# A change to a kernel

A Trainium2 kernel in Tile for eight cores. Each change is traced through the code before it is run; then its result is given, and at the end why.

## The inputs

From the reference program:

~~~python
D_MODEL = 1024
BATCH = 1
SEQ = 512
DEPTH = 2
D_MIX = 1024
MLA_HEADS = 8
QK_NOPE = 64
QK_ROPE = 32
QK_HEAD = QK_NOPE + QK_ROPE
V_HEAD = 64
Q_LORA = 384
KV_LORA = 256
MLA_WIDTH = MLA_HEADS * V_HEAD
ROPE_THETA = 10000.0
Q_BLOCK = 128
POOL_WINDOWS = (2, 4, 8, 16)
POOL_GROUPS = len(POOL_WINDOWS)
POOL_WIDTH = D_MIX - MLA_WIDTH
POOL_GROUP_DIM = POOL_WIDTH // POOL_GROUPS
D_IN = Q_LORA + KV_LORA + QK_ROPE + POOL_WIDTH
D_FF = 2816
EPS = 1e-6
kernel_name = "hybrid_mla_pool_macaron_encoder"
_drawn_inputs = setup_float32
def setup_float32(seed: int = 0) -> dict:
    key = jax.random.key(0)
    ks = jax.random.split(key, 20)
    f32 = jnp.float32
    def w(k, shape, fan_in):
        return jax.random.normal(k, shape, f32) * (fan_in ** -0.5)
    def gain(k, shape):
        return 1.0 + 0.02 * jax.random.normal(k, shape, f32)
    return {
        "x": jax.random.normal(ks[0], (BATCH, SEQ, D_MODEL), f32),
        "ffn1_norm": gain(ks[1], (DEPTH, D_MODEL)),
        "ffn1_w_gu": w(ks[2], (DEPTH, D_MODEL, 2 * D_FF), D_MODEL),
        "ffn1_w_down": w(ks[3], (DEPTH, D_FF, D_MODEL), D_FF),
        "mix_norm": gain(ks[4], (DEPTH, D_MODEL)),
        "w_in": w(ks[5], (DEPTH, D_MODEL, D_IN), D_MODEL),
        "q_lat_norm": gain(ks[6], (DEPTH, Q_LORA)),
        "kv_lat_norm": gain(ks[7], (DEPTH, KV_LORA)),
        "w_uq": w(ks[8], (DEPTH, Q_LORA, MLA_HEADS * QK_HEAD), Q_LORA),
        "w_uk": w(ks[9], (DEPTH, KV_LORA, MLA_HEADS * QK_NOPE), KV_LORA),
        "w_uv": w(ks[10], (DEPTH, KV_LORA, MLA_HEADS * V_HEAD), KV_LORA),
        "q_norm": gain(ks[11], (DEPTH, QK_HEAD)),
        "k_norm": gain(ks[12], (DEPTH, QK_HEAD)),
        "w_pool": w(ks[13], (DEPTH, POOL_GROUPS, POOL_GROUP_DIM, POOL_GROUP_DIM), POOL_GROUP_DIM),
        "pool_scale": gain(ks[14], (DEPTH, POOL_WIDTH)),
        "w_out": w(ks[15], (DEPTH, D_MIX, D_MODEL), D_MIX),
        "ffn2_norm": gain(ks[16], (DEPTH, D_MODEL)),
        "ffn2_w_gu": w(ks[17], (DEPTH, D_MODEL, 2 * D_FF), D_MODEL),
        "ffn2_w_down": w(ks[18], (DEPTH, D_FF, D_MODEL), D_FF),
    }
def setup_float32(seed=0):
    import zlib
    import numpy as np
    out = dict(_drawn_inputs(seed))
    spreads = {}
    factors = {'ffn1_norm': 4.879,
     'mix_norm': 3.926,
     'q_lat_norm': 8.0,
     'kv_lat_norm': 8.0,
     'q_norm': 8.0,
     'k_norm': 8.0,
     'pool_scale': 4.023,
     'ffn2_norm': 6.246}
    for name, (base, spread) in spreads.items():
        noise = np.random.default_rng([zlib.crc32(name.encode()), seed]).standard_normal(out[name].shape)
        drawn = base * np.exp(spread * noise) if base else spread * noise
        out[name] = __import__('jax').numpy.asarray(drawn.astype(out[name].dtype))
    for name, factor in factors.items():
        out[name] = (out[name] * factor).astype(out[name].dtype)
    return out
def setup_inputs():
    return {k: jnp.asarray(v).astype(jnp.bfloat16) for k, v in setup_float32(0).items()}
~~~

## The kernel

This version passes the check below. Parts that the changes do not touch are left out, as marked.

~~~python
import numpy as np
import ml_dtypes
import concourse.bass as bass
from concourse import mybir
ALL = ("core_a", "core_b", "hbm")
BF = mybir.dt.bfloat16
F32 = mybir.dt.float32
F16 = mybir.dt.float16
I32 = mybir.dt.int32
ACT = mybir.ActivationFunctionType
ALU = mybir.AluOpType
AX = mybir.AxisListType
GROUPS = [list(range(8))]
EPS = 1e-6
HID = 352
LAT = {"P": 0.2, "V": 0.13, "S": 0.2}
# ... lines 17 to 33 left out
def _band_table():
    out = np.zeros((8, 128, 5, 128), np.float32)
    for core in range(8):
# ... lines 37 to 39 left out
        for i in range(512):
            lo, hi = max(i - left, 0), min(i + right + 1, 512)
            full[lo:hi, i] = 1.0 / (hi - lo)
# ... lines 43 to 46 left out
class Ev:
    def __init__(self):
        self.t = None
class Sched:
    def __init__(self):
        self.free = {"P": 0.0, "V": 0.0, "S": 0.0}
        self.threads = []
        self.n = 0
    def spawn(self, gen, t, prio=0):
        ev = Ev()
        self.n += 1
        self._next({"gen": gen, "prio": prio, "n": self.n, "ev": ev}, t, None)
        return ev
    def _next(self, th, t, eng):
        self.now = t + LAT.get(eng, 0.0)
        try:
            th["req"] = th["gen"].send(eng)
        except StopIteration:
            th["ev"].t = self.now
            return
        if isinstance(th["req"], tuple):
            th["req"], th["sp"] = {th["req"][0]: th["req"][1]}, th["req"][2] if len(th["req"]) > 2 else 0
        else:
            th["sp"] = 0
        same = eng == "P" and isinstance(th["req"], dict) and "P" in th["req"]
        th["t"] = t if same else self.now
        self.threads.append(th)
    def run(self):
        while self.threads:
            best = None
            for th in self.threads:
                r = th["req"]
                if isinstance(r, Ev):
                    if r.t is None:
                        continue
                    key = (max(th["t"], r.t), -1, 0, th["n"])
                    eng = None
                elif isinstance(r, float):
                    key, eng = (th["t"] + r, -1, 0, th["n"]), None
                else:
                    eng = min(r, key=lambda e: max(th["t"], self.free[e]) + r[e])
                    key = (max(th["t"], self.free[eng]), th["sp"], th["prio"], th["n"])
                if best is None or key < best[0]:
                    best = (key, th, eng)
            key, th, eng = best
            self.threads.remove(th)
            if eng is None:
                self._next(th, key[0], None)
            else:
                end = key[0] + th["req"][eng]
                self.free[eng] = end
                self._next(th, end, eng)
def kernel(tc, ins, outs):
    nc = tc.nc
    v, s, pe, sp = nc.vector, nc.scalar, nc.tensor, nc.sync
    out = outs[0]
    ident_d = nc.inline_tensor(np.eye(128).astype(ml_dtypes.bfloat16), name="ident_tab")
    rope_d = nc.inline_tensor(_rope_table(), name="rope_tab")
    band_d = nc.inline_tensor(_band_table(), name="band_tab")
    sc = Sched()
    with (
        tc.sbuf_pool(name="const", bufs=1) as cp,
        tc.sbuf_pool(name="wts", bufs=1) as wp,
        tc.sbuf_pool(name="act", bufs=2) as ap,
        tc.sbuf_pool(name="st", bufs=2) as stp,
        tc.psum_pool(name="ps", bufs=1) as pp,
    ):
        def bank(tag, dtype=F32, shape=None):
# ... lines 115 to 137 stand in the diff
        wdn = [wp.tile([128, 3, 1024], BF, name=f"wdn{i}") for i in range(3)]
        for w in wgu:
            nc.gpsimd.memset(w[:, :, :, HID:384], 0.0)
        def load_gu(f):
            l, key = f // 2, ("ffn1", "ffn2")[f % 2]
            src = ins[key + "_w_gu"][l].rearrange("(c p) n -> p c n", p=128)
            for cc in range(4):
                for h in range(2):
                    sp.dma_start(
                        out=wgu[f % 3][:, cc * 2 : cc * 2 + 2, h, 0:HID],
                        in_=src[:, cc * 2 : cc * 2 + 2, bass.ds(pid * HID + h * 2816, HID)],
                    )
        def load_dn(f):
            l, key = f // 2, ("ffn1", "ffn2")[f % 2]
            dsrc = ins[key + "_w_down"][l]
            for t in range(2):
                sp.dma_start(out=wdn[f % 3][:, t, :], in_=dsrc[t * 128 : t * 128 + 128, :])
            sp.dma_start(out=wdn[f % 3][0:96, 2, :], in_=dsrc[256:352, :])
        rope = cp.tile([128, 4, 64], F32, name="rope")
        band = cp.tile([128, 5, 128], BF, name="band")
        mixw = [{}, {}]
        def load_mix(l):
            m = mixw[l]
            m["uqb"] = wp.tile([128, 3, 96], BF, name=f"wuqb{l}")
            sp.dma_start(out=m["uqb"][:], in_=ins["w_uq"][l].rearrange("(t p) n -> p t n", p=128))
            m["ukvb"] = wp.tile([128, 2, 128], BF, name=f"wukvb{l}")
            sp.dma_start(out=m["ukvb"][:, :, 0:64], in_=ins["w_uk"][l].rearrange("(t p) n -> p t n", p=128))
            sp.dma_start(out=m["ukvb"][:, :, 64:128], in_=ins["w_uv"][l].rearrange("(t p) n -> p t n", p=128))
            m["latg"] = wp.tile([128, 5], BF, name=f"latg{l}")
            sp.dma_start(out=m["latg"][:, 0:3], in_=ins["q_lat_norm"][l].rearrange("(t p) -> p t", p=128))
            sp.dma_start(out=m["latg"][:, 3:5], in_=ins["kv_lat_norm"][l].rearrange("(t p) -> p t", p=128))
            m["qkb"] = wp.tile([128, 2, 96], BF, name=f"qkgb{l}")
            sp.dma_start(out=m["qkb"][:, 0, :], in_=ins["q_norm"][l].partition_broadcast(128))
            sp.dma_start(out=m["qkb"][:, 1, :], in_=ins["k_norm"][l].partition_broadcast(128))
            m["pool"] = wp.tile([128, 64], BF, name=f"wpool{l}")
            sp.dma_start(out=m["pool"][:], in_=ins["w_pool"][l, 0])
            m["psb"] = wp.tile([128, 1], BF, name=f"psb{l}")
            sp.dma_start(out=m["psb"][64:128, :], in_=ins["pool_scale"][l].unsqueeze(1))
            m["out"] = wp.tile([128, 1024], BF, name=f"wout{l}")
            sp.dma_start(out=m["out"][0:64, :], in_=ins["w_out"][l, bass.ds(pid * 64, 64), :])
# ... lines 178 to 191 stand in the diff
        load_mix(0)
        load_gu(1)
        load_dn(1)
        load_gu(2)
        load_dn(2)
        load_mix(1)
        def prep_mix(l):
            m = mixw[l]
            E = lambda dv, ds: {"V": dv, "S": ds}
            def ev(e, dst, src, scale=None):
                if e == "S":
                    s.activation(dst, src, ACT.Copy, scale=1.0 if scale is None else scale)
                elif scale is None:
                    v.tensor_copy(dst, src)
                else:
                    v.tensor_scalar(dst, src, scale, None, ALU.mult)
            lg = wp.tile([128, 5], F32, name=f"latgf{l}")
            ev((yield E(0.07, 0.2)), lg[:], m["latg"][:])
            m["uq"] = wp.tile([128, 3, 128], F16, name=f"wuq{l}")
            m["ukv"] = wp.tile([128, 2, 128], F16, name=f"wukv{l}")
            for t in range(3):
                ev((yield E(0.15, 0.2)), m["uq"][:, t, 0:96], m["uqb"][:, t, :], lg[:, t : t + 1])
            for t in range(2):
                ev((yield E(0.15, 0.2)), m["ukv"][:, t, :], m["ukvb"][:, t, :], lg[:, 3 + t : 4 + t])
            ev((yield E(0.1, 0.2)), m["uq"][:, :, 96:112], m["uq"][:, :, 80:96])
            ev((yield E(0.1, 0.2)), m["uq"][:, :, 112:128], m["uq"][:, :, 64:80])
            m["ps"] = wp.tile([128, 1], F32, name=f"pscale{l}")
            ev((yield E(0.07, 0.2)), m["ps"][64:128, :], m["psb"][64:128, :])
            g = wp.tile([128, 2, 96], F32, name=f"qkg{l}")
            ev((yield E(0.15, 0.2)), g[:, 0, :], m["qkb"][:, 0, :], 1.0 / 16)
            ev((yield E(0.15, 0.2)), g[:, 1, :], m["qkb"][:, 1, :], float(np.sqrt(96.0)))
            tab = wp.tile([128, 4, 256], F32, name=f"qktab{l}")
            for i, o_pe, o_n in ((0, 64, 0), (1, 128, 192)):
                bc = lambda a, b: g[:, i, a:b].unsqueeze(1).to_broadcast([128, 4, b - a])
                yield ("V", 0.35)
                v.tensor_copy(tab[:, :, o_n : o_n + 64], bc(0, 64))
                yield ("V", 0.25)
                v.tensor_tensor(tab[:, :, o_pe : o_pe + 32], rope[:, :, 0:32], bc(64, 96), ALU.mult)
                yield ("V", 0.15)
                v.tensor_tensor(tab[:, :, o_pe + 32 : o_pe + 48], rope[:, :, 32:48], bc(80, 96), ALU.mult)
                yield ("V", 0.15)
                v.tensor_tensor(tab[:, :, o_pe + 48 : o_pe + 64], rope[:, :, 48:64], bc(64, 80), ALU.mult)
            m["tab"] = tab
        def rsqrt(val, n, o):
            y = stp.tile([128, n], I32, tag=f"rs0_{n}", bufs=4, name="rs0")
            yield ("V", 0.08)
            v.tensor_scalar(y[:], val.bitcast(I32), -0.5, float(0x5F1FFFF9), ALU.mult, ALU.add)
            y = y[:].bitcast(F32)
            for it, (k0, k1) in enumerate(((-0.703952253, 0.703952253 * 2.38924456), (-0.5, 1.5))):
                a = stp.tile([128, n], F32, tag=f"rsa_{n}", bufs=4, name="rsa")
                b = stp.tile([128, n], F32, tag=f"rsb_{n}", bufs=4, name="rsb")
                y1 = stp.tile([128, n], F32, tag=f"rsy_{n}_{it}", bufs=4, name="rsy")
                yield ("V", 0.08)
                v.tensor_tensor(a[:], y, y, ALU.mult)
                yield ("V", 0.08)
                v.scalar_tensor_tensor(b[:], a[:], k0, val, ALU.mult, ALU.mult)
                yield ("V", 0.08)
                v.scalar_tensor_tensor(y1[:], b[:], k1, y, ALU.add, ALU.mult)
                y = y1[:]
            o[0] = y
        def broadcast(dst, src, stream, **pat):
            with tc.collective(replica_groups=GROUPS, shared_outs=[dst], sems=1, stream=stream) as cc:
                (sem,) = cc.sems
                inc = cc.remote_dma_broadcast_einops(dst, src, remote_sem=sem, **pat)
                cc.wait_inc(sem, inc, acquire=[dst])
        def copy(e, dst, src, **kw):
            if e == "S":
                s.activation(dst, src, ACT.Copy, **kw)
            else:
                v.tensor_copy(dst, src)
        xT, xa = {}, {}
        def norm_gather(j, kind, l):
            x = xT[j]
            sq = ap.tile([128, 8, 16], BF, tag=f"sq{j}", bufs=1, name="sq")
            yield ("S", 0.2)
            s.activation(sq[:], x[:], ACT.Square)
            xg = ap.tile([128, 8, 16], F32, tag=f"xg{j}", bufs=1, name="xg")
            g = gains[:, kind, l, :].unsqueeze(2).to_broadcast([128, 8, 16])
            def gained():
                yield gready
                yield ("V", 0.2)
                v.tensor_tensor(xg[:], x[:], g, ALU.mult)
            sc.spawn(gained(), sc.now - 0.15, -1)
            ps = bank(f"a{j}", F32, [128, 16])
            yield ("P", 0.25, -2)
            for c in range(8):
                pe.matmul(ps[:], lhsT=ones[:], rhs=sq[:, c, :], start=(c == 0), stop=(c == 7))
            val = stp.tile([128, 16], F32, tag="val", bufs=4, name="val")
            yield ("V", 0.08)
            v.tensor_scalar(val[:], ps[:], 1.0 / 1024, EPS, ALU.mult, ALU.add)
            o = [None]
            yield from rsqrt(val[:], 16, o)
            xn = ap.tile([128, 8, 16], F16, tag=f"xn{j}", bufs=2, name="xn")
            yield ("V", 0.2)
# ... lines 286 to 294 stand in the diff
                e = yield (eng or {"S": 0.48, "V": 0.6})
                src = ps[:].rearrange("p c (S r) -> p S c r", r=16)
                copy(e, part[:, :, hf * 4 : hf * 4 + 4, :], src)
            for hf in range(2):
                ps = bank(("a", "b")[hf] + str(j), F32, [128, 4, 128])
                yield ("P", dur * 4, pr)
                for c in range(4):
                    mm(ps[:, c, :], hf * 4 + c)
                evs.append(sc.spawn(evac(ps, hf, None), sc.now))
            yield evs[0]
            yield evs[1]
# ... lines 306 to 324 stand in the diff
            w, x = wgu[f % 3], xa[j]
            gp, up = bank(f"a{j}", F32, [128, 3, 128]), bank(f"b{j}", F32, [128, 3, 128])
            th = ap.tile([128, 3, 128], F32, tag="th", bufs=3, name="th")
            sg = ap.tile([128, 3, 128], F32, tag="sg", bufs=3, name="sg")
            h = ap.tile([128, 3, 128], F16, tag=f"h{j}", bufs=1, name="h")
            def silu(t0, t1):
                n = t1 - t0
                yield ("S", 0.05 + 0.105 * n)
                s.activation(th[:, t0:t1], gp[:, t0:t1], ACT.Tanh, scale=0.5)
                yield ("V", 0.06 + 0.135 * n)
                v.scalar_tensor_tensor(sg[:, t0:t1], th[:, t0:t1], 1.0, gp[:, t0:t1], ALU.add, ALU.mult)
                yield ("V", 0.06 + 0.135 * n)
                v.scalar_tensor_tensor(h[:, t0:t1], sg[:, t0:t1], 1.0 / 32, up[:, t0:t1], ALU.mult, ALU.mult)
            evs = []
            for t in range(3):
                for hh, ps in ((0, gp), (1, up)):
                    yield ("P", 0.53, pr)
                    for c in range(8):
# ... lines 343 to 349 stand in the diff
                if t == 1:
                    evs.append(sc.spawn(silu(0, 2), sc.now))
                if t == 2:
                    evs.append(sc.spawn(silu(2, 3), sc.now))
            yield evs[0]
            yield evs[1]
            if j == 1 and f % 2 == 0:
                pgo[f // 2].t = sc.now
            def mm(ps, c):
                for t in range(3):
                    k = 128 if t < 2 else 96
                    pe.matmul(
                        ps,
                        lhsT=wdn[f % 3][0:k, t, c * 128 : c * 128 + 128],
                        rhs=h[0:k, t, :],
# ... lines 365 to 371 stand in the diff
            d = {"front": [Ev() for _ in range(4)], "prow_ev": [Ev() for _ in range(4)]}
            d["prow"] = wp.tile([128, 4, 128], F16, name=f"prow{l}")
            d["qT"] = wp.tile([128, 4, 128], F16, name=f"qT{l}")
            d["kT"] = wp.tile([128, 4, 128], F16, name=f"kT{l}")
            d["vb"] = wp.tile([128, 4, 66], F16, name=f"vb{l}")
            d["qk"] = wp.tile([128, 4, 2, 97], F16, name=f"qk{l}")
            nc.gpsimd.memset(d["kT"][96:97, :, :], -1.0)
            nc.gpsimd.memset(d["vb"][:, :, 64:65], 1.0)
# ... lines 380 to 433 stand in the diff
            tq = ap.tile([128, 256], F32, tag="tq", bufs=4, name="tq")
            def sumsq(col, lo, hi):
                junk = ap.tile([128, 96], BF, tag="junk", bufs=4, name="junk")
                yield ("S", 0.25)
                s.activation(junk[:, 0 : hi - lo], ph[:, lo:hi], ACT.Square, accum_out=ss[:, col : col + 1])
            def gainrope():
                yield ("V", 0.34)
                v.tensor_tensor(tq[:], ph[:, 0:256], m["tab"][:, j, :], ALU.mult)
                pv = tq[:, 64:192].rearrange("p (a b) -> p a b", a=2)
                yield ("V", 0.1)
                v.tensor_tensor(pv[:, :, 0:32], pv[:, :, 0:32], pv[:, :, 32:64], ALU.add)
            t0 = sc.now
            eq = [sc.spawn(sumsq(*a), t0) for a in ((1, 128, 160), (2, 192, 256), (0, 0, 96))]
            val = stp.tile([128, 3], F32, tag="val3", bufs=4, name="val3")
            tt = stp.tile([128, 4], F32, tag="tt", bufs=4, name="tt")
            yield ("V", 0.08)
            v.tensor_tensor(tt[:, 0:2], ph[:, 320:322], epsc[:], ALU.add)
            yield ("V", 0.08)
            v.tensor_copy(val[:, 1:2], tt[:, 1:2])
            eg = sc.spawn(gainrope(), sc.now)
            ep = sc.spawn(prow(), sc.now)
            for e in eq:
                yield e
            yield ("V", 0.08)
            v.scalar_tensor_tensor(tt[:, 2:3], ss[:, 1:2], tt[:, 1:2], ss[:, 2:3], ALU.mult, ALU.add)
            yield ("V", 0.08)
            v.scalar_tensor_tensor(val[:, 0:1], tt[:, 0:1], EPS, ss[:, 0:1], ALU.mult, ALU.add)
            yield ("V", 0.08)
            v.scalar_tensor_tensor(val[:, 2:3], tt[:, 1:2], 96.0 * EPS, tt[:, 2:3], ALU.mult, ALU.add)
            o = [None]
            yield from rsqrt(val[:], 3, o)
            r = o[0]
            qk = d["qk"]
            yield eg
            def kscale():
                yield ("V", 0.08)
                v.scalar_tensor_tensor(tt[:, 3:4], r[:, 2:3], tt[:, 1:2], r[:, 1:2], ALU.mult, ALU.mult)
                yield ("V", 0.08)
                v.tensor_scalar(qk[:, j, 1, 64:96], tq[:, 128:160], tt[:, 3:4], None, ALU.mult)
            ek = sc.spawn(kscale(), sc.now)
            def vscale():
                yield ("S", 0.2)
                s.activation(d["vb"][:, j, 0:64], ph[:, 256:320], ACT.Copy, scale=r[:, 1:2])
            def qscale():
                yield ("V", 0.1)
                v.tensor_scalar(qk[:, j, 0, 0:96], tq[:, 0:96], r[:, 0:1], None, ALU.mult)
            eqs = sc.spawn(qscale(), sc.now)
            yield ("S", 0.2)
            s.activation(qk[:, j, 1, 0:64], tq[:, 192:256], ACT.Copy, scale=r[:, 2:3])
            evv = sc.spawn(vscale(), sc.now)
# ... lines 484 to 486 left out
            pt = bank(f"b{j}", F16, [96, 2, 128])
            yield ("P", 0.14, 1)
            pe.transpose(pt[:, 1, :], qk[:, j, 1, 0:96], id16[:])
            pe.transpose(pt[:, 0, :], qk[:, j, 0, 0:96], id16[:])
            yield ("S", 0.16)
            s.activation(d["kT"][0:96, j, :], pt[:, 1, :], ACT.Copy)
            yield ("V", 0.12)
            v.tensor_copy(d["qT"][0:96, j, :], pt[:, 0, :])
            yield evv
        def attend(l, j):
            m, d = mixw[l], mx[l]
            qk, qT, kT, vb, prow = d["qk"], d["qT"], d["kT"], d["vb"], d["prow"]
            ay = ap.tile([128, 128], F16, tag=f"ay{j}", bufs=1, name="ay")
            def pool():
                pm = bank(f"b{j}", F32, [128, 128])
                terms = [(j, 0 if j == 0 else (2 if j == 3 else 1))]
                if j < 3:
                    terms.append((j + 1, 3))
                if j > 0:
                    terms.append((j - 1, 4))
                yield ("P", 0.2, 3)
                for n, (jj, b) in enumerate(terms):
                    pe.matmul(pm[:], lhsT=prow[:, jj, :], rhs=band[:, b, :], start=(n == 0), stop=(n == len(terms) - 1))
                mxd = ap.tile([128, 128], F16, tag="mxd", bufs=4, name="mxd")
                yield ("S", 0.16)
                s.activation(mxd[:], pm[:], ACT.Copy)
                py = bank(f"b{j}", F32, [128, 128])
                yield ("P", 0.07, 3)
                pe.matmul(py[64:128, :], lhsT=m["pool"][:], rhs=mxd[:], start=True, stop=True)
                yield ("S", 0.25)
                s.activation(ay[64:128, :], py[64:128, :], ACT.Copy, scale=m["ps"][64:128, :])
            pd = sc.spawn(pool(), sc.now, 3)
            ps = bank(f"a{j}", F32, [128, 512])
            yield ("P", 0.27, 2)
            pe.matmul(ps[:], lhsT=qT[0:96, j, :], rhs=kT[0:96, :, :], start=True, stop=True)
            yield ("V", 0.6)
            v.tensor_reduce(qk[:, j, 0, 96:97], ps[:], AX.X, ALU.max)
            pt = bank(f"a{j}", F16, [97, 128])
            yield ("P", 0.07, 1)
            pe.transpose(pt[:], qk[:, j, 0, :], id16[:])
            yield ("V", 0.1)
            v.tensor_copy(qT[96:97, j, :], pt[96:97, :])
            yield pd
            st = bank(f"b{j}", F32, [128, 4, 128])
            yield ("P", 0.27, 1)
            for t in range(4):
                pe.matmul(st[:, t, :], lhsT=kT[0:97, t, :], rhs=qT[0:97, j, :], start=True, stop=True)
            pT = ap.tile([128, 4, 128], F16, tag=f"pT{j}", bufs=1, name="pT")
            yield ("S", 0.48)
            s.activation(pT[:], st[:], ACT.Exp, scale=16.0)
            po = bank(f"a{j}", F32, [128, 65])
            yield ("P", 0.15, 1)
            for t in range(4):
                pe.matmul(po[:], lhsT=pT[:, t, :], rhs=vb[:, t, 0:65], start=(t == 0), stop=(t == 3))
            rc = stp.tile([128, 1], F32, tag="rc", bufs=4, name="rc")
            yield ("V", 0.07)
            v.reciprocal(rc[:], po[:, 64:65])
            av = ap.tile([128, 64], F16, tag="av", bufs=4, name="av")
            yield ("V", 0.12)
            v.tensor_scalar(av[:], po[:, 0:64], rc[:], None, ALU.mult)
            pa = bank(f"a{j}", F16, [64, 128])
            yield ("P", 0.07, 1)
            pe.transpose(pa[:], av[:], id16[:])
            yield ("V", 0.12)
            v.tensor_copy(ay[0:64, :], pa[:])
            def mm(dst, c):
                pe.matmul(dst, lhsT=m["out"][:, c * 128 : c * 128 + 128], rhs=ay[:], start=True, stop=True)
            yield from evac_reduce(j, mm, 0.07, id16, 4)
        gready = Ev()
# ... lines 556 to 561 stand in the diff
            v.memset(epsc[:, 1:2], EPS)
            gps = bank("b0", BF, [128, 48])
            yield ("P", 0.1)
            pe.transpose(gps[:], gsrc[:], ident[0:48, 0:48])
# ... lines 566 to 590 stand in the diff
                yield from front(l, j)
                mx[l]["front"][j].t = sc.now
# ... lines 593 to 599 stand in the diff
            yield ("P", 0.1)
            pe.transpose(pt[:], xo[:].rearrange("p r c -> p (r c)"), ident[:])
            xr = ap.tile([128, 128], BF, tag=f"xr{j}", bufs=1, name="xr")
            yield ("V", 0.12)
            v.tensor_copy(xr[:], pt[:])
            fin = ap.tile([128, 8, 128], BF, tag=f"fin{j}", bufs=1, name="fin")
            broadcast(fin[:], xr[:], f"ag{j}", repeat="R p f -> S p R f")
            sp.dma_start(
                out=out[0, j * 128 : j * 128 + 128, :].rearrange("(R r) (c d) -> (r c) R d", r=16, c=8),
                in_=fin[:],
            )
        def reload():
            for e in mx[0]["front"]:
                yield e
# ... lines 614 to 619 stand in the diff
        ET = mybir.EngineType
# ... lines 621 to 627 stand in the diff
~~~

## The check

Each version is built for the chip and then run in the instruction-level simulator with its race detector on. The run must end, and the outputs must be finite and agree with the reference within bounds. A version can fail by a data race, a semaphore race, a deadlock, NaN or inf, wrong values, a read of memory that it has not written, or a refusal by the build. The simulator fills memory that was never written with NaN and refuses most reads of bytes that still belong to an earlier tile. Tile gives a tile its slot at its first write; tiles of one tag take their slots in the order in which the code first writes them, while other ready work may be reordered; a deadlock over slots is found when the kernel is built. The race detector takes semaphore waits and drains, with what follows from them, as order. Queue order serves between TensorE's matmuls and transposes, except in the row-tile case below; on another engine it does not order a compute instruction's write after an earlier compute instruction's read, whatever the distance. It also counts as data races, when nothing orders them, two engines on one PSUM bank and 32-partition quadrant, reads included; two matmuls from different row tiles of one tiling mode into one bank and quadrant; and two Pool instructions in which different Q7 cores both read or both write the same 16 partitions, the cores being counted from each operand's start partition. A wait on an engine's compute instruction covers its earlier compute instructions. Most reads of SBUF or PSUM bytes last written under another tensor's name are refused, padding included.

## Change 1, to the kernel above

~~~diff
--- before.py
+++ after.py
@@ -115,23 +115,21 @@
             return pp.tile(shape or [128, 512], dtype, tag=tag, bufs=1, name="bk" + tag)
         ident = cp.tile([128, 128], BF, name="ident")
         s.dma_start(out=ident[:], in_=ident_d[:, :])
-        pid = nc.sync.partition_id()
-        x0 = cp.tile([128, 4, 128], BF, name="x0")
-        for j in range(4):
-            sp.dma_start(
-                out=x0[:, j, :],
-                in_=ins["x"][0, bass.ds(pid * 16 + 128 * j, 16), :].rearrange("r (c d) -> (r c) d", c=8),
-            )
+        xrow = [ap.tile([128, 1024], BF, tag=f"fin{j}", bufs=1, name=f"xrow{j}") for j in range(4)]
+        sp.dma_start(out=xrow[0][:], in_=ins["x"][0, 0:128, :])
         gsrc = cp.tile([48, 128], BF, name="gsrc")
         for n, key in enumerate(("ffn1_norm", "mix_norm", "ffn2_norm")):
             s.dma_start(
                 out=gsrc[n * 16 : n * 16 + 16, :], in_=ins[key][:, :].rearrange("l (c d) -> (l c) d", c=8)
             )
+        pid = nc.sync.partition_id()
+        x0 = cp.tile([128, 4, 128], BF, name="x0")
         id16 = cp.tile([128, 128], F16, name="id16")
         id8 = cp.tile([128, 128], F16, name="id8")
-        sel = cp.tile([128, 64], F16, name="sel")
+        sel = cp.tile([128, 2, 64], F16, name="sel")
         ones = cp.tile([128, 128], BF, name="ones")
         lones = cp.tile([128, 2], BF, name="lones")
+        warm = cp.tile([128, 128], BF, name="warm")
         epsc = cp.tile([128, 2], F32, name="epsc")
         gains = cp.tile([128, 3, 2, 8], F32, name="gains")
         wgu = [wp.tile([128, 8, 2, 384], BF, name=f"wgu{i}") for i in range(3)]
@@ -178,14 +176,28 @@
             sp.dma_start(out=m["out"][64:128, :], in_=ins["w_out"][l, bass.ds(pid * 64 + 512, 64), :])
         wlat = wp.tile([128, 8, 768], BF, name="wlat")
         wrow = wp.tile([128, 8, 128], BF, name="wrow")
+        wls = wp.tile([128, 8, 128], BF, name="wls")
+        nc.gpsimd.memset(wls[:, :, 80:96], 0.0)
         def load_in(l):
             wic = ins["w_in"][l].rearrange("(c p) n -> p c n", p=128)
+            wlt = ins["w_in"][l][:, 0:640].rearrange("(c p) (t n) -> p c t n", p=128, n=128)
+            for t in range(5):
+                sp.dma_start(out=wls[:, :, t * 16 : t * 16 + 16], in_=wlt[:, :, t, bass.ds(pid * 16, 16)])
+            sp.dma_start(out=wls[:, :, 96:128], in_=wic[:, :, 640:672])
             for cc in range(4):
                 sp.dma_start(out=wlat[:, cc * 2 : cc * 2 + 2, :], in_=wic[:, cc * 2 : cc * 2 + 2, 0:768])
             sp.dma_start(out=wrow[:], in_=wic[:, :, bass.ds((pid // 2) * 128 + 672, 128)])
-            mixw[l]["lat"], mixw[l]["row"] = wlat, wrow
+            mixw[l].update(lat=wlat, row=wrow, ls=wls)
         load_gu(0)
+        sp.dma_start(out=xrow[1][:], in_=ins["x"][0, 128:256, :])
         load_dn(0)
+        for j in range(2, 4):
+            sp.dma_start(out=xrow[j][:], in_=ins["x"][0, j * 128 : j * 128 + 128, :])
+        for j in range(4):
+            sp.dma_start(
+                out=x0[:, j, :],
+                in_=ins["x"][0, bass.ds(pid * 16 + 128 * j, 16), :].rearrange("r (c d) -> (r c) d", c=8),
+            )
         sp.dma_start(out=rope[:], in_=rope_d[:, :, :])
         sp.dma_start(out=band[:], in_=band_d[bass.ds(pid, 1), :, :, :].rearrange("o p b f -> (o p) b f"))
         load_in(0)
@@ -286,9 +298,53 @@
             v.tensor_tensor(xn[:], xg[:], o[0].unsqueeze(1).to_broadcast([128, 8, 16]), ALU.mult)
             dst = ap.tile([128, 8, 128], F16, tag=f"xa{j}", bufs=2, name="xa")
             broadcast(dst[:], xn[:].rearrange("p c r -> p (c r)"), f"ag{j}", repeat="R p f -> S p R f")
-            xa[j] = dst
+            xa[j] = lambda c: dst[:, :, c * 16 : c * 16 + 16]
             yield 3.5
-        def evac_reduce(j, mm, dur, idm, pr, last=False):
+        def first_norm(j):
+            xr = xrow[j]
+            junk = ap.tile([128, 1024], BF, tag=f"part{j}", bufs=1, name="xjunk")
+            ss = stp.tile([128, 1], F32, tag="xss", bufs=4, name="xss")
+            yield ("S", 1.0)
+            s.activation(junk[:], xr[:], ACT.Square, accum_out=ss[:])
+            val = stp.tile([128, 1], F32, tag="xval", bufs=4, name="xval")
+            yield ("V", 0.08)
+            v.tensor_scalar(val[:], ss[:], 1.0 / 1024, EPS, ALU.mult, ALU.add)
+            o = [None]
+            yield from rsqrt(val[:], 1, o)
+            xs = ap.tile([128, 8, 128], F16, tag=f"recv{j}", bufs=2, name="xs")
+            yield ("V", 0.35)
+            v.tensor_scalar(xs[:].rearrange("p c d -> p (c d)"), xr[:], o[0], None, ALU.mult)
+            pt = bank(f"a{j}", F16, [128, 8, 128])
+            dst = ap.tile([128, 8, 128], F16, tag=f"xa{j}", bufs=2, name="xa")
+            g = gains[:, 0, 0, :]
+            yield gready
+            evs = []
+            def ev_v():
+                yield ("V", 0.62)
+                v.tensor_tensor(
+                    dst[:, 0:4, :], pt[:, 0:4, :], g[:, 0:4].unsqueeze(2).to_broadcast([128, 4, 128]), ALU.mult
+                )
+            def ev_s():
+                for c in range(4, 8):
+                    yield ("S", 0.2)
+                    s.activation(dst[:, c, :], pt[:, c, :], ACT.Copy, scale=g[:, c : c + 1])
+            for hf in range(2):
+                yield ("P", 0.45)
+                for c in range(hf * 4, hf * 4 + 4):
+                    pe.transpose(pt[:, c, :], xs[:, c, :], id16[:])
+                evs.append(sc.spawn((ev_v, ev_s)[hf](), sc.now))
+            for e in evs:
+                yield e
+            xa[j] = lambda c: dst[:, c, :]
+        def load_xT(j):
+            pt = bank(f"b{j}", BF, [128, 128])
+            yield ("P", 0.1)
+            pe.transpose(pt[:], x0[:, j, :], ident[:])
+            t = ap.tile([128, 8, 16], F32, tag=f"xT{j}", bufs=2, name="xT")
+            yield ("V", 0.2)
+            v.tensor_copy(t[:], pt[:].rearrange("p (r c) -> p c r", c=8))
+            xT[j] = t
+        def evac_reduce(j, mm, dur, idm, pr, last=False, on_pe=True):
             part = ap.tile([128, 8, 8, 16], F16, tag=f"part{j}", bufs=1, name="part")
             evs = []
             def evac(ps, hf, eng):
@@ -306,19 +362,25 @@
             recv = ap.tile([128, 8, 128], F16, tag=f"recv{j}", bufs=2, name="recv")
             broadcast(recv[:], part[:].rearrange("p S c r -> p S (c r)"), f"aa{j}", rearrange="R p S f -> S p R f")
             yield 2.6
-            red = bank(f"a{j}", F32, [128, 128])
-            yield ("P", 0.53, -1)
-            for r in range(8):
-                pe.matmul(red[:], lhsT=idm[:], rhs=recv[:, r, :], start=(r == 0), stop=(r == 7))
+            if on_pe:
+                red = bank(f"a{j}", F32, [128, 128])
+                yield ("P", 0.53, -1)
+                for r in range(8):
+                    pe.matmul(red[:], lhsT=idm[:], rhs=recv[:, r, :], start=(r == 0), stop=(r == 7))
+            else:
+                red = ap.tile([128, 128], F32, tag=f"red{j}", bufs=1, name="red")
+                yield ("V", 1.14)
+                v.tensor_reduce(red[:], recv[:].rearrange("p R f -> p f R"), AX.X, ALU.add)
+            k = 8.0 if idm is id8 and not on_pe else 1.0
             yield ("V", 0.2)
             rv = red[:].rearrange("p (c r) -> p c r", c=8)
             if last:
                 xo = ap.tile([128, 16, 8], BF, tag=f"xo{j}", bufs=1, name="xo")
-                v.tensor_tensor(xo[:].rearrange("p r c -> p c r"), rv, xT[j][:], ALU.add)
+                v.scalar_tensor_tensor(xo[:].rearrange("p r c -> p c r"), rv, k, xT[j][:], ALU.mult, ALU.add)
                 xT[j] = xo
                 return
             xn = ap.tile([128, 8, 16], F32, tag=f"xT{j}", bufs=2, name="xT")
-            v.tensor_tensor(xn[:], rv, xT[j][:], ALU.add)
+            v.scalar_tensor_tensor(xn[:], rv, k, xT[j][:], ALU.mult, ALU.add)
             xT[j] = xn
         def ffn(f, j, last=False):
             pr = 10 + 10 * f
@@ -343,7 +405,7 @@
                         pe.matmul(
                             ps[:, t, :],
                             lhsT=w[:, c, hh, t * 128 : t * 128 + 128],
-                            rhs=x[:, :, c * 16 : c * 16 + 16],
+                            rhs=x(c),
                             start=(c == 0),
                             stop=(c == 7),
                         )
@@ -365,7 +427,7 @@
                         start=(t == 0),
                         stop=(t == 2),
                     )
-            yield from evac_reduce(j, mm, 0.2, id8, pr - 5, last)
+            yield from evac_reduce(j, mm, 0.2, id8, pr - 5, last, on_pe=(f != 1 and j > 1))
         pgo = [Ev(), Ev()]
         mx = []
         for l in range(2):
@@ -380,54 +442,83 @@
             mx.append(d)
         def front(l, j):
             m, d, x = mixw[l], mx[l], xa[j]
-            zl = bank(f"a{j}", F32, [128, 4, 128])
-            zb = bank(f"b{j}", F32, [128, 3, 128])
-            la = ap.tile([128, 8, 128], F16, tag=f"la{j}", bufs=1, name="la")
             lsq = ap.tile([128, 5, 128], BF, tag=f"lsq{j}", bufs=1, name="lsq")
+            evs = []
             def z(ps, w):
                 for c in range(8):
-                    pe.matmul(ps, lhsT=w[:, c, :], rhs=x[:, :, c * 16 : c * 16 + 16], start=(c == 0), stop=(c == 7))
-            evs = []
-            def evac(src, lo, hi, nsq):
-                n = hi - lo
-                e = yield {"S": 0.05 + 0.107 * n, "V": 0.06 + 0.135 * n}
-                copy(e, la[:, lo:hi, :], src)
-                if nsq:
-                    yield ("V", 0.06 + 0.067 * nsq)
-                    v.tensor_tensor(lsq[:, lo : lo + nsq], la[:, lo : lo + nsq], la[:, lo : lo + nsq], ALU.mult)
+                    pe.matmul(ps, lhsT=w[:, c, :], rhs=x(c), start=(c == 0), stop=(c == 7))
             pr = 18 + 20 * l
-            for t in range(4):
+            if j < 3:
+                zb = bank(f"b{j}", F32, [128, 2, 128])
+                yield ("P", 0.53, pr - 3)
+                z(zb[:, 0, :], m["ls"])
+                lb = ap.tile([128, 2, 128], F16, tag=f"lb{j}", bufs=1, name="lb")
+                e = yield {"S": 0.16, "V": 0.2}
+                copy(e, lb[:, 0, :], zb[:, 0, :])
+                lt = ap.tile([128, 5, 128], F16, tag=f"la{j}", bufs=1, name="la")
+                broadcast(
+                    lt[:], lb[0:80, 0, :], f"la{j}", repeat="R (t j) f -> S (R j) t f", sizes={"t": 5}
+                )
+                arrive = sc.now + 3.2
                 yield ("P", 0.53, pr)
-                z(zl[:, t, :], m["lat"][:, :, t * 128 : t * 128 + 128])
-                if t == 1:
-                    evs.append(sc.spawn(evac(zl[:, 0:2], 0, 2, 2), sc.now))
-            evs.append(sc.spawn(evac(zl[:, 2:4], 2, 4, 2), sc.now))
-            for t in range(2):
-                yield ("P", 0.53, pr)
-                z(zb[:, t, :], m["lat"][:, :, 512 + t * 128 : 640 + t * 128])
-            yield ("P", 0.53, pr)
-            z(zb[:, 2, :], m["row"][:])
-            evs.append(sc.spawn(evac(zb[:], 4, 7, 1), sc.now))
-            yield evs[0]
-            yield evs[1]
+                z(zb[:, 1, :], m["row"])
+                e = yield {"S": 0.16, "V": 0.2}
+                copy(e, lb[:, 1, :], zb[:, 1, :])
+                la, kpe, ksel, zt = lt, lb[:, 0, :], sel[:, 1, :], lb[:, 1, :]
+                if arrive > sc.now:
+                    yield float(arrive - sc.now)
+                def squares():
+                    yield ("V", 0.4)
+                    v.tensor_tensor(lsq[:], la[:], la[:], ALU.mult)
+                evs = [sc.spawn(squares(), sc.now)] * 3
+            else:
+                zl = bank(f"a{j}", F32, [128, 4, 128])
+                zb = bank(f"b{j}", F32, [128, 3, 128])
+                la = ap.tile([128, 8, 128], F16, tag=f"la{j}", bufs=1, name="la")
+                def evac(src, lo, hi, nsq):
+                    n = hi - lo
+                    e = yield {"S": 0.05 + 0.107 * n, "V": 0.06 + 0.135 * n}
+                    copy(e, la[:, lo:hi, :], src)
+                    if nsq:
+                        yield ("V", 0.06 + 0.067 * nsq)
+                        v.tensor_tensor(lsq[:, lo : lo + nsq], la[:, lo : lo + nsq], la[:, lo : lo + nsq], ALU.mult)
+                for t in range(4):
+                    yield ("P", 0.53, pr)
+                    z(zl[:, t, :], m["lat"][:, :, t * 128 : t * 128 + 128])
+                    if t == 1:
+                        evs.append(sc.spawn(evac(zl[:, 0:2], 0, 2, 2), sc.now))
+                evs.append(sc.spawn(evac(zl[:, 2:4], 2, 4, 2), sc.now))
+                for t in range(2):
+                    yield ("P", 0.53, pr)
+                    z(zb[:, t, :], m["lat"][:, :, 512 + t * 128 : 640 + t * 128])
+                evs.append(sc.spawn(evac(zb[:, 0:2], 4, 6, 1), sc.now))
+                kpe, ksel, zt = la[:, 5, :], sel[:, 0, :], la[:, 6, :]
+                yield evs[0]
+                yield evs[1]
             ph = bank(f"a{j}", F32, [128, 322])
-            zr = None
             yield ("P", 0.07 * 3, 1)
             for t in range(3):
                 pe.matmul(ph[:, 0:128], lhsT=la[:, t, :], rhs=m["uq"][:, t, :], start=(t == 0), stop=(t == 2))
+            if j < 3:
+                yield evs[0]
             for t in range(3):
                 pe.matmul(ph[:, 320:321], lhsT=lsq[:, t, :], rhs=lones[:, 0:1], start=(t == 0), stop=(t == 2))
             yield evs[2]
             yield ("P", 0.07 * 4, 1)
             for t in range(2):
                 pe.matmul(ph[:, 192:320], lhsT=la[:, 3 + t, :], rhs=m["ukv"][:, t, :], start=(t == 0), stop=(t == 1))
-            pe.matmul(ph[:, 128:192], lhsT=la[0:32, 5, :], rhs=sel[0:32, :], start=True, stop=True)
+            pe.matmul(ph[:, 128:192], lhsT=kpe, rhs=ksel, start=True, stop=True)
             for t in range(2):
                 pe.matmul(ph[:, 321:322], lhsT=lsq[:, 3 + t, :], rhs=lones[:, 1:2], start=(t == 0), stop=(t == 1))
             def prow():
+                if j == 3:
+                    yield ("P", 0.53, 1)
+                    z(zb[:, 2, :], m["row"])
+                    yield ("S", 0.16)
+                    s.activation(zt, zb[:, 2, :], ACT.Copy)
                 zr = bank(f"b{j}", F32, [128, 128])
                 yield ("P", 0.07, 1)
-                pe.matmul(zr[:], lhsT=la[:, 6, :], rhs=id16[:], start=True, stop=True)
+                pe.matmul(zr[:], lhsT=zt, rhs=id16[:], start=True, stop=True)
                 yield ("S", 0.16)
                 s.activation(d["prow"][:, j, :], zr[:], ACT.Copy)
             ss = stp.tile([128, 4], F32, tag="ss", bufs=4, name="ss")
@@ -556,6 +647,7 @@
         def consts():
             yield ("V", 0.1)
             v.memset(ones[:], 1.0)
+            v.memset(warm[:], 1.0)
             v.memset(lones[:, 0:1], 0.25)
             v.memset(lones[:, 1:2], 1.0 / 256)
             v.memset(epsc[:, 0:1], 96.0 * EPS)
@@ -566,25 +658,22 @@
             yield ("V", 0.1)
             v.tensor_copy(gains[:].rearrange("p a b c -> p (a b c)"), gps[:])
             gready.t = sc.now
-            yield 3.0
             yield ("V", 0.2)
             v.tensor_copy(id16[:], ident[:])
             yield ("V", 0.2)
             v.tensor_scalar(id8[:], ident[:], 8.0, None, ALU.mult)
-            yield ("V", 0.2)
-            v.tensor_copy(sel[:, 0:32], ident[:, 0:32])
-            v.tensor_copy(sel[:, 32:48], ident[:, 16:32])
-            v.tensor_copy(sel[:, 48:64], ident[:, 0:16])
+            for i in range(2):
+                yield ("V", 0.2)
+                for o, a, n in ((0, 0, 32), (32, 16, 16), (48, 0, 16)):
+                    v.tensor_copy(sel[:, i, o : o + n], ident[:, i * 96 + a : i * 96 + a + n])
         def chunk(j):
-            pt = bank(f"a{j}", BF, [128, 128])
-            yield ("P", 0.1)
-            pe.transpose(pt[:], x0[:, j, :], ident[:])
-            t = ap.tile([128, 8, 16], F32, tag=f"xT{j}", bufs=2, name="xT")
-            yield ("V", 0.2)
-            v.tensor_copy(t[:], pt[:].rearrange("p (r c) -> p c r", c=8))
-            xT[j] = t
             for l in range(2):
-                yield from norm_gather(j, 0, l)
+                if l == 0:
+                    yield from first_norm(j)
+                    yield ffn0[j]
+                else:
+                    yield from norm_gather(j, 0, l)
+                stage[(2 * l, j)].t = sc.now
                 yield from ffn(2 * l, j)
                 yield from norm_gather(j, 1, l)
                 yield prepped[l]
@@ -593,7 +682,9 @@
                 for e in mx[l]["front"]:
                     yield e
                 yield from attend(l, j)
+                stage[("x", l, j)].t = sc.now
                 yield from norm_gather(j, 2, l)
+                stage[(2 * l + 1, j)].t = sc.now
                 yield from ffn(2 * l + 1, j, l == 1)
             xo = xT[j]
             pt = bank(f"a{j}", BF, [128, 128])
@@ -614,6 +705,21 @@
             load_in(1)
             load_gu(3)
             load_dn(3)
+        stage = {}
+        for f in range(4):
+            for j in range(4):
+                stage[(f, j)] = Ev()
+        for l in range(2):
+            for j in range(4):
+                stage[("x", l, j)] = Ev()
+        def keep_warm(begin, end):
+            if begin is not None:
+                yield begin
+            ps = bank("b0", F32, [128, 128])
+            while end.t is None:
+                yield ("P", 0.1, 99)
+                if end.t is None:
+                    pe.matmul(ps[:], lhsT=warm[:], rhs=warm[:], start=True, stop=True)
         def late(gen, t):
             yield t
             yield from gen
@@ -621,7 +727,12 @@
         with tc.manual_schedule(engines={ET.PE, ET.Activation, ET.DVE}):
             sc.spawn(consts(), 0.0, 0)
             prepped = [sc.spawn(late(prep_mix(l), pgo[l]), 0.0, 9) for l in range(2)]
+            ffn0 = [Ev() for _ in range(4)]
+            ffn0[0].t = ffn0[1].t = ffn0[2].t = ffn0[3].t = 0.0
             for j in range(4):
-                sc.spawn(chunk(j), 0.3 + 0.4 * j, j)
+                sc.spawn(chunk(j), (0.3, 3.0, 6.5, 8.0)[j], j)
+                sc.spawn(late(load_xT(j), 9.0 + 0.1 * j), 0.0, 8)
+            for l in range(2):
+                sc.spawn(keep_warm(stage[("x", l, 0)], stage[(2 * l + 1, 0)]), 0.0, 99)
             sc.spawn(reload(), 0.0, 9)
             sc.run()
~~~

### Trace

1. Diff, in order.
 - `x0` loads move later. `xrow[j]`, [128,1024] BF, tag `fin{j}`, loads full rows. `sel` becomes [128,2,64]; `warm` is new.
 - `wls` [128,8,128]: memset on 80:96, DMA slices at t*16, DMA on 96:128.
 - `xa[j]` becomes a lambda.
 - `first_norm`: tags part{j}, recv{j}, xa{j}, bank a{j}. `load_xT`: bank b{j}, tag xT{j}.
 - `evac_reduce` gains `on_pe` and factor `k`. `ffn` uses `x(c)`.
 - `front` for j<3 gathers latents; j=3 moves the row projection into `prow`.
 - `consts` loses `yield 3.0`. `chunk` calls `first_norm`. `keep_warm` uses bank b0.
 - Spawn times become 0.3, 3.0, 6.5, 8.0, and `load_xT(j)` is spawned at 9.0+0.1j.

2. `wls` columns. Column t*16+i holds `w_in` column t*128+pid*16+i. The broadcast sends `lb[0:80]` as (t j) to partitions R*16+j, slot t, so latent t*128+R*16+j lands at partition R*16+j. This matches the uq and ukv row order. Partitions 96..127 of `lb[:,0,:]` hold columns 640..671. `sel[:,1,:]` selects `ident[:, 96+a...]`, so rows 96..127. Columns 80:96 are zeroed. The layout is consistent.

3. `sel[:,0,:]` with `la[:,5,:]` now reads 128 partitions. Are rows 32..127 written? `wlat` covers 768 columns and evac(4,6) writes slot 5 on every partition; `ident` rows beyond 32 are zero in those columns. The product is the old one.

4. The `on_pe=False` branch. `on_pe=(f != 1 and j > 1)`: for j=0, f=0 VectorE reduces recv over R into F32 SBUF, with k=8.0 since idm is id8. `k*rv + xT` equals the old id8 result. The `h` factor 1/32 is unchanged. `attend` keeps the default on_pe=True with id16 and k=1. Values hold.

5. `first_norm`. xs is F16; eight F16 transposes fill [128,8,128], 2 KiB, exactly one bank. Chunk c of columns c*128.. transposed gives partition d, free row, so `dst[:, c, :]` is feature-major, and `x(c)` returns it. The gains index [:,0,0,c] fits. id16 is written in `consts` before 3.66 in scheduler time. The junk tile (tag part{j}) and xs (tag recv{j}) are dead or released before reuse.

6. `keep_warm`. Its tile in b0 is written only between stage ("x",l,0) and (2l+1,0). Chunk 0 is in `norm_gather` there and uses a0 only. After each grant it checks `end.t is None`, and `end.t` is set before `ffn` emits its `up` matmuls. No overlap with another b0 tile follows.

7. `load_xT(0)` takes `bank("b0")`. PSUM tags have bufs=1, and PE order is fixed by `manual_schedule`, so emission order is what `Sched` picks. Question: is any other b0 tile open, with PE writes still to be emitted, when this transpose is emitted? `ffn(0,0)` takes `up = bank("b0")`, written by three separate hh=1 groups for t=0,1,2. The times need to be run.

8. Chunk 0. S 1.0 from 0.3 ends 1.3, resumes at 1.5. One V step for val plus seven in `rsqrt` (one, then 2*3), each 0.08+0.13=0.21: 1.5+1.68=3.18. xs: 3.18-3.53, resumes 3.66. gready is long set (the consts steps before it end below 1 us). Transposes: P 3.66-4.11 and 4.11-4.56. ev_v starts at 4.31, V until 4.93. ev_s starts at 4.76, with four steps of 0.2+0.2, done at 6.36. `ffn0[0].t` is 0.0, so it holds nothing. `ffn(0,0)` requests P at 6.36 with sp=10.

9. Chunk 1. S 3.0-4.0, resumes 4.2. val: V 4.2-4.28, resumes 4.41. VectorE is busy with ev_v until 4.93; seven rsqrt steps then reach 6.40, and xs reaches 6.88. It asks for P at 6.88 with sp=0.

10. PE order from 6.36. gp t=0: 6.36-6.89. Chunk 1's transposes win on sp: 6.89-7.34, 7.34-7.79. up t=0: 7.79-8.32, which is the first write of `up`, so `up` now owns b0. gp t=1: 8.32-8.85. up t=1: 8.85-9.38. Chunk 2 began at 6.5 and its V chain lasts past 9.38, so it does not take P in between.

11. `late(load_xT(0), 9.0)` resumes at 9.0 and yields `("P", 0.1)`, sp=0, prio 8. At PE free time 9.38 the keys are (9.38,0,8,..) for the load and (9.38,10,0,..) for chunk 0's gp t=2. The load wins. The transpose into the b0 tile `pt` is emitted here, before gp t=2 and up t=2.

12. Consequence. `pt` needs the single b0 slot at its first write. That slot belongs to `up`, whose release depends on all its accessors: the up t=2 matmuls, later in the same PE stream, and the `silu` reads, of which the last follows those matmuls. The transpose therefore waits for instructions behind it in its own in-order queue. Nothing in `load_xT` waits for `ffn(0,0)`.

13. Could a small timing error remove this? `up` is open from 7.79 until silu(2,3) has read it, beyond 10.5. The load would have to come before 7.79 or after that read; the margin is more than one microsecond on both sides. `Sched` uses fixed constants, so the order is the same in every build. For j=1, chunk 1's ev_s waits on ScalarE behind chunk 3's square (8.0-9.0), so its ffn opens `up` in b1 after 9.38 and `load_xT(1)` finds b1 free. j=2 and j=3 are later still. Only j=0 collides.

14. Remaining: for j=3 `prow` writes `zb[:,2,:]` late in b3 and drains it before `zr`. It asks for PE immediately, while the next b3 tile `pt` comes only after the rsqrt chain, so the two look ordered. The lines at 484-486 are left out and do not alter step 12.

15. Weighing. The layouts, scales and warm-up bank close. The b0 slot cycle in steps 10-12 is certain on the printed constants and is found while the kernel is built, ahead of any value. The forecast is a deadlock between `load_xT(0)`'s transpose and `ffn(0,0)`'s `up` tile.

Verdict before the run: it deadlocks (chance of passing: 7 in 100).

### Result

The version deadlocked.

~~~text
concourse.bass_interp.DeadlockException: Deadlock detected!
Tile bkb0_381 (needed by I-387, InstMatmult from kernel.py::342) is waiting for a slot of tag 'b0' of pool 'ps' (bufs=1); all of that tag's slots are held by bkb0_334.
If the tiles on a line above must be live at the same time, raise bufs= for their tag or give some of them another tag.
Core 0, ins I-390, InstMatmult from kernel.py::342 deadlocked waiting for instruction I-387, InstMatmult from kernel.py::342 to start in instruction I-390
Core 0, ins I-396, InstMatmult from kernel.py::342 deadlocked waiting for instruction I-390, InstMatmult from kernel.py::342 to start in instruction I-396
Core 0, ins I-399, InstTensorCopy from kernel.py::345 deadlocked waiting for instruction I-387, InstMatmult from kernel.py::342 to complete in instruction I-399
Core 0, ins I-403, InstMatmult from kernel.py::405 deadlocked waiting for instruction I-400, InstMatmult from kernel.py::342 to start in instruction I-403
Core 0, ins I-404, InstMatmult from kernel.py::405 deadlocked waiting for instruction I-403, InstMatmult from kernel.py::405 to start in instruction I-404
Core 0, ins I-405, InstMatmult from kernel.py::405 deadlocked waiting for instruction I-404, InstMatmult from kernel.py::405 to start in instruction I-405
Core 0, ins I-408, InstMatmult from kernel.py::405 deadlocked waiting for instruction I-407, InstMatmult from kernels/tile
~~~

## Trying a fix

Steps 7 and 10 to 12 already found this. `I-387` at line 342 is the transpose of `load_xT(0)`, and `bkb0_381` is its `pt`. The holder `bkb0_334` is `up` of `ffn(0, 0)`, whose later matmuls at line 405, such as `I-403`, queue behind the loads. The message is cut.

~~~diff
--- before.py
+++ after.py
@@ -362,4 +362,6 @@
             recv = ap.tile([128, 8, 128], F16, tag=f"recv{j}", bufs=2, name="recv")
             broadcast(recv[:], part[:].rearrange("p S c r -> p S (c r)"), f"aa{j}", rearrange="R p S f -> S p R f")
+            if j not in xT:
+                yield from load_xT(j)
             yield 2.6
             if on_pe:
@@ -732,5 +734,4 @@
             for j in range(4):
                 sc.spawn(chunk(j), (0.3, 3.0, 6.5, 8.0)[j], j)
-                sc.spawn(late(load_xT(j), 9.0 + 0.1 * j), 0.0, 8)
             for l in range(2):
                 sc.spawn(keep_warm(stage[("x", l, 0)], stage[(2 * l + 1, 0)]), 0.0, 99)
~~~

Each `load_xT(j)` now runs in its own chunk after both halves of `part` are evacuated, when `up` and the `b{j}` partial tile have no accesses left to emit, and before `xT[j]` is read. All four chunks are covered, whatever the modelled times. `keep_warm` starts much later. The new order shifts later grants a little. The larger risk is a fault the build had not reached: the latent broadcast, the shared `th` and `sg` slots, or `prow` for chunk 3. Chance of passing: 74 in 100.

The patched version passed the check.

The run confirms that the patched order builds and passes; it does not test the two edits apart, and the patched version was not run on a chip. The patch cures the fault. It gives up the timed early load: `yield 2.6` now starts only after the transpose and copy. A helper spawned at the same point and awaited before `xT[j]` is read would also serve.

## Why change 1 failed

The deciding rule is one slot per tag, held until its last accessor, under a fixed PE order. It comes from `bufs=1` in `bank`, from `manual_schedule` and from the message. Before the change `chunk` emitted this transpose itself, into `bank(f"a{j}")`, ahead of its own `ffn`, so program order protected it.

On a chip. The build stops while the instructions are being ordered, so no program exists and nothing reaches a chip.

The trace in hindsight. The forecast was right, and by the real cause. Step 12 decided it, on the order built in steps 8 to 11. The times there are off because step 8 ignored `consts` on VectorE: "1.5+1.68=3.18" should be 3.42, since the two `sel` grants run 1.42 to 1.62 and 1.75 to 1.95. That makes step 8's "requests P at 6.36" false in turn: the ffn request comes at 6.60. Step 9's "busy with ev_v until 4.93" is until 5.17, and its "asks for P at 6.88" is 6.91. Step 10's "up t=0: 7.79-8.32" is 8.03 to 8.56. Step 10's "up t=1: 8.85-9.38" puts that group ahead of the load, and step 11's "At PE free time 9.38" should be 9.09: PE frees there after gp t=1, the load wins over up t=1, and so up t=1 is also behind it. Step 13 has `up` open at 7.79 where it is 8.03, so its early margin is thinner than it reckoned: the load's grant at 9.09 comes 1.06 later and its request at 9.0 only 0.97 later. The conclusion stands. The first run settled the doubt about b0, and the patched version passed, so no second fault stood behind it for the check.

To carry over. When a change spawns a helper by time that writes a tile of a tag whose slots can all be held, under a fixed engine order, replay the scheduler with every thread's grants. Check whether a tile holding such a slot still has an access that is emitted behind the helper on that engine, or that depends on one emitted there.
